# A change to a kernel

A Trainium2 kernel in raw Bass for eight cores. Each change is traced through the code before it is run; then its result is given, and at the end why.

## The inputs

From the reference program:

~~~python
D_MODEL = 1024
BATCH = 8
SEQ = 2048
DEPTH = 1
N_MEM = 256
D_MIX = D_MODEL
D_HGRN = D_MIX // 2
D_POOL = D_MIX - D_HGRN
HGRN_HEADS = 4
HGRN_HEAD_DIM = D_HGRN // HGRN_HEADS
CHUNK = 64
POOL_WINDOWS = (2, 4, 8, 16)
POOL_GROUPS = len(POOL_WINDOWS)
POOL_GROUP_DIM = D_POOL // POOL_GROUPS
D_IN_PROJ = 4 * D_HGRN + D_POOL
D_FF = ((8 * D_MODEL // 3 + 255) // 256) * 256
XA_HEADS = 4
XA_HEAD_DIM = D_MODEL // XA_HEADS
ALPHA = (2.0 * DEPTH) ** 0.25
BETA = (8.0 * DEPTH) ** -0.25
LN_EPS = 1e-5
RMS_EPS = 1e-6
def setup_inputs(seed: int = 0) -> dict:
    key = jax.random.key(seed)
    ks = jax.random.split(key, 26)
    L = DEPTH
    nrm = lambda k, shape, scale: jax.random.normal(k, shape, jnp.float32) * scale
    return {
        "x": nrm(ks[0], (BATCH, SEQ, D_MODEL), 1.0),
        "mem": nrm(ks[1], (BATCH, N_MEM, D_MODEL), 1.0),
        "w_ffn1_in": nrm(ks[2], (L, D_MODEL, 2 * D_FF), D_MODEL ** -0.5),
        "w_ffn1_out": nrm(ks[3], (L, D_FF, D_MODEL), BETA * D_FF ** -0.5),
        "ln1_g": 1.0 + nrm(ks[4], (L, D_MODEL), 0.02),
        "ln1_b": nrm(ks[5], (L, D_MODEL), 0.02),
        "w_mix_in": nrm(ks[6], (L, D_MODEL, D_IN_PROJ), D_MODEL ** -0.5),
        "hgrn_lb": nrm(ks[7], (L + 1, D_HGRN), 0.5),
        "hgrn_gnorm": 1.0 + nrm(ks[8], (L, HGRN_HEAD_DIM), 0.02),
        "pool_w": nrm(ks[9], (L, POOL_GROUPS, POOL_GROUP_DIM, POOL_GROUP_DIM), POOL_GROUP_DIM ** -0.5),
        "pool_scale": 1.0 + nrm(ks[10], (L, D_POOL), 0.1),
        "w_mix_out": nrm(ks[11], (L, D_MIX, D_MODEL), BETA * D_MIX ** -0.5),
        "ln2_g": 1.0 + nrm(ks[12], (L, D_MODEL), 0.02),
        "ln2_b": nrm(ks[13], (L, D_MODEL), 0.02),
        "xa_wq": nrm(ks[14], (L, D_MODEL, D_MODEL), D_MODEL ** -0.5),
        "xa_wk": nrm(ks[15], (L, D_MODEL, D_MODEL), D_MODEL ** -0.5),
        "xa_wv": nrm(ks[16], (L, D_MODEL, D_MODEL), BETA * D_MODEL ** -0.5),
        "xa_wo": nrm(ks[17], (L, D_MODEL, D_MODEL), BETA * D_MODEL ** -0.5),
        "ln3_g": 1.0 + nrm(ks[18], (L, D_MODEL), 0.02),
        "ln3_b": nrm(ks[19], (L, D_MODEL), 0.02),
        "w_ffn2_in": nrm(ks[20], (L, D_MODEL, 2 * D_FF), D_MODEL ** -0.5),
        "w_ffn2_out": nrm(ks[21], (L, D_FF, D_MODEL), BETA * D_FF ** -0.5),
        "ln4_g": 1.0 + nrm(ks[22], (L, D_MODEL), 0.02),
        "ln4_b": nrm(ks[23], (L, D_MODEL), 0.02),
    }
~~~

## The kernel

This version passes the check below. Parts that the changes do not touch are left out, as marked.

~~~python
from contextlib import ExitStack
import numpy as np
import concourse.bass as bass
import concourse.mybir as mybir
from concourse.bass_utils import run_bass_kernel_spmd
F32 = mybir.dt.float32
BF16 = mybir.dt.bfloat16
I32 = mybir.dt.int32
AF = mybir.ActivationFunctionType
ALU = mybir.AluOpType
AX = mybir.AxisListType
D = 1024
KC = 8
DFF = 2816
JC = 22
NMEM = 256
ALPHA = 2.0 ** 0.25
# ... lines 18 to 24 left out
S = 2048
NT = S // 128
TG = 512
F1 = 12.0
HT = 228.4
STEP = 3.46
YT = 4.75
# ... lines 32 to 34 left out
M0 = F1 + 2 * HT - PACE["lead"]
# ... lines 36 to 46 left out
HT2 = 40 * STEP2 + 16 * YT
MIX = dict(sc=-3.688, mask=-1.008, pm=1.775, add=3.666, mul=0.982, sb=7.196, o=4.872, osq=6.569, ostd=6.688, osg=2.552,
# ... lines 49 to 52 left out
LN = dict(mom=0.285, var=1.827, std=1.7, cen=3.588, nrm=6.78, nb=8.565, store=8.235, tr=11.686)
def t_ffn(f, half, s):
    if f == 0:
        return F1 + HT * half + (STEP * s if half or s > 3 else (-5.0, -2.4, 11.0, 11.8)[s])
    if half:
        return F2 + HT2 + STEP * s
    return F2 + FX[s] if s < 4 else F2 + STEP2 * (s - 4)
def t_y(g, nh):
    if g < 16 or g >= 48:
        f, i = (0, g) if g < 16 else (1, g - 48)
        return t_ffn(f, i // 8, 44) + (2 * (i % 8) + nh) * YT
    if g < 32:
        return t_tile(g - 16) + MIX["out"] + 1.8 * nh
    return t_a(g - 32) + ATT["out"] + 1.8 * nh
def t_res(g, nh):
    return t_y(g, nh) + (4.8 if g < 16 or g >= 48 else 1.75)
# ... lines 69 to 74 left out
SEQ = sorted(range(64), key=lambda g: t_y(g, 0))
AT = {g: n for n, g in enumerate(SEQ)}
def t_x(tt):
    if tt < 8:
        return (0.0, 1.0, 5.0, 6.0, 9.2, 9.6, 15.2, 15.6)[tt]
    return F1 + 105.0 + 7.0 * (tt - 8)
FIRST = ((0, 0, 2.5), (0, 1, 7.0), (1, 0, 8.0), (1, 1, 10.0), (2, 0, 15.0), (3, 0, 17.0), (2, 1, 23.0), (3, 1, 24.0))
def step(f, half, s):
    if (f, half) == (1, 0) and s < 8:
        return s % 4, s // 4
    return 2 * (s // 4) + s % 2, s // 2 % 2
def hslot(f, j):
    if f == 0 or j >= 12:
        return j
    return j + 8 if j < 4 else j - 4
def last_use(f, half, j):
    return max(s for s in range(44) if step(f, half, s)[0] == j)
PROJ_AT = dict(f=(0.922, 8.689, 8.227, 7.889), i=(13.675, 22.59, 23.323, 20.219), q=(33.534, 31.608, 34.035, 34.056),
               g=(25.598, 43.601, 44.871, 53.435), v=(45.622, 47.826, 42.212, 53.869))
PROJ = sorted([(kind, j, off) for kind, offs in PROJ_AT.items() for j, off in enumerate(offs)], key=lambda t: t[2])
MIXW = dict(tanh=2.283, log=12.566, log_h=-2.629, cum=16.346, cum_h=0.151, exp=22.126, exp_h=1.446, nexp=22.057, kd=19.87,
            kd_h=4.419, gl=17.547, g=25.861, kt=24.626, kt_h=12.333, qd=-0.33)
T_Q = [off for kind, j, off in PROJ if kind == "q"]
PREP = [("mt", ti) for ti in range(2)]
for kind1, kind2 in (("kt", "k2"), ("vt", "v2")):
    for hp in range(2):
        PREP += [(kind1, hp, dc) for dc in range(4)]
# ... lines 102 to 108 stand in the diff
        k = next(gen, None)
        if k is not None:
            heads.append((k, i, gen))
    while heads:
        head = min(heads, key=lambda t: t[:2])
        heads.remove(head)
        k = next(head[2], None)
        if k is not None:
            heads.append((k, head[1], head[2]))
def bank_table():
    plan = []
    for tt in range(NT):
        plan.append((t_x(tt), 4 + tt % 2, ("x", tt)))
    for f in range(2):
        for half in range(2):
            for s in range(44):
                plan.append((t_ffn(f, half, s), s % 2, ("gate", f, half, s)))
                plan.append((t_ffn(f, half, s) + STEP / 2, 2 + s % 2, ("up", f, half, s)))
# ... lines 127 to 132 stand in the diff
        for n, (kind, j, off) in enumerate(PROJ):
            plan.append((t_w(u) + off, n % 2, (kind, u, j)))
    for i in range(NT):
        b = t_tile(i)
        plan.append((b + MIX["sc"], PB["sc"], ("sc", i)))
        if i < NT - 1:
            plan.append((b + MIX["pm"], PB["pm"], ("pm", i)))
        plan.append((b + MIX["o"], PB["o"], ("o", i)))
        plan.append((b + MIX["pool"], PB["pool"], ("pool", i)))
    for i in range(NT):
        for hp in range(2):
            plan.append((t_a(i) + 1.75 * hp, PB["as1" if i < 8 else "as2"] + hp, ("as", i, hp)))
    count = [0] * 8
    table = {}
    for slot, bank, key in sorted(plan):
        table[key] = (bank, count[bank])
        count[bank] += 1
    return table
def build():
    nc = bass.Bass("TRN2", target_bir_lowering=False)
    def din(name, shape):
        return nc.dram_tensor(name, list(shape), F32, kind="ExternalInput").ap()
    x_d = din("x", [S, D])
    mem_d = din("mem", [NMEM, D])
    wf_in_d = [din("wf1_in", [JC, 128, KC * 256]), din("wf2_in", [JC, 128, KC * 256])]
    wf_out_d = [din("wf1_out", [128, JC * D]), din("wf2_out", [128, JC * D])]
# ... lines 159 to 164 left out
    wo_d = din("wo", [2, 128, 4 * D])
# ... lines 166 to 169 left out
    out_d = nc.dram_tensor("out", [S, D], F32, kind="ExternalOutput").ap()
# ... lines 171 to 176 left out
    with st:
        AW = 53200
        arena = st.enter_context(nc.sbuf_tensor("arena", [128, AW], F32))
        psb = [st.enter_context(nc.psum_tensor(f"ps{i}", [128, 512], F32))[:] for i in range(8)]
        sems = {}
        def sem(name):
            if name not in sems:
                sems[name] = st.enter_context(nc.semaphore(name))
            return sems[name]
        class Alloc:
            def __init__(self, base, end):
                self.off = base
                self.end = end
            def view(self, words, dt, shape):
                v = arena[:, self.off:self.off + words]
                if dt is not F32:
                    v = v.bitcast(dt)
                self.off += words
                assert self.off <= self.end, f"region overflow {self.off} {self.end}"
                if len(shape) == 2:
                    return v.rearrange("p (a b) -> p a b", a=shape[0])
                if len(shape) == 3:
                    return v.rearrange("p (a b c) -> p a b c", a=shape[0], b=shape[1])
                return v
            def f32(self, *shape):
                return self.view(int(np.prod(shape)), F32, shape)
            def bf16(self, *shape):
                return self.view(int(np.prod(shape)) // 2, BF16, shape)
        A = Alloc(0, AW)
        XT = A.bf16(KC, S)
        identB = A.bf16(128)
        zt = [A.f32(D) for _ in range(4)]
        nb = [A.bf16(D) for _ in range(2)]
        gain = A.f32(D)
        shift = A.f32(D)
        stat = [A.f32(4) for _ in range(4)]
# ... lines 213 to 218 stand in the diff
        lbt = A.f32(4)
        fsc = A.f32(4)
        fbi = A.f32(4)
        nfac = A.f32(4)
        scanmask = A.bf16(TG)
        P_WI = A.off
        P_SG = P_WI + 4096
        P_H = P_SG + 1024
        P_WO = P_H + 11264
        P_S = P_WO + 11264
        P_END = P_S + 9728
        assert P_END <= AW, P_END
        A = Alloc(P_WI, P_S)
        wi = [A.bf16(KC, 256) for _ in range(4)]
        sg = [A.f32(TG), A.f32(TG)]
        H = A.bf16(JC, 1024)
        wo = A.bf16(JC, D)
        A = Alloc(P_S, P_END)
# ... lines 237 to 240 left out
        A = Alloc(A.off - 2048, P_END)
        xb = [A.bf16(D) for _ in range(8)]
        A = Alloc(P_S, P_S + 4096)
        identF = A.f32(128)
        iotf = A.f32(128)
        ioti = arena[:, A.off:A.off + 128].bitcast(I32)
        A.off += 128
# ... lines 248 to 251 left out
        bstage = arena[:, A.off:A.off + 1152]
# ... lines 253 to 257 left out
        A = Alloc(P_END - 2048, P_END)
# ... lines 259 to 261 left out
        A = Alloc(P_WI, P_H)
# ... lines 263 to 265 left out
        A = Alloc(P_H, P_S)
# ... lines 267 to 269 left out
        P_E = A.off
        E = A.f32(4, TG)
        P_Q = A.off
        qd = [A.bf16(4, TG), qd1]
        P_K = A.off
        kd0 = A.bf16(4, TG)
        assert A.off == P_WO
# ... lines 277 to 281 left out
        bands = arena[:, A.off:A.off + 1152]
# ... lines 283 to 292 left out
        G = A.f32(4, NT)
        A = Alloc(P_S, P_END)
# ... lines 295 to 298 left out
        A = Alloc(P_S, P_END)
        K2 = A.bf16(KC, D)
        V2 = A.bf16(KC, D)
        A = Alloc(P_E, P_WO)
# ... lines 303 to 306 left out
        A = Alloc(P_WO + 18 * 512, P_S)
# ... lines 308 to 319 left out
        def ps(key):
            return psb[BANK[key][0]]
        def full(key):
            return sem(f"ps{BANK[key][0]}_full")
        def free(key):
            return sem(f"ps{BANK[key][0]}_free")
        def before(key):
            return BANK[key][1]
        def after(key):
            return BANK[key][1] + 1
        def bank_free(e, key):
            if before(key):
                e.wait_ge(free(key), before(key))
        def mm_chain(e, out, pairs):
            n = len(pairs)
            ins = None
            for i, (l, r) in enumerate(pairs):
                ins = e.matmul(out, l, r, start=(i == 0), stop=(i == n - 1))
            return ins
        def transposes(e, key, tiles):
            v = ps(key).bitcast(BF16)
            ins = None
            for n, src in enumerate(tiles):
# ... lines 343 to 346 left out
        def ln_gain_pool(e):
            for l, name in ((0, "0"), (1, "1"), (2, "2a"), (2, "2b"), (3, "3")):
                if name == "0":
                    yield F1 + 70.0
                    e.wait_ge(full(("up", 0, 0, 18)), after(("up", 0, 0, 18)))
# ... lines 352 to 354 left out
                else:
                    last = {"1": 15, "2b": 31, "3": 47}[name]
                    yield t_res(last, 1) + 9.0 if l < 3 else t_ffn(1, 0, 30)
                    e.wait_ge(sem("ln_out"), AT[last] + 1)
# ... lines 359 to 367 left out
        def z_load(e, n):
            g = SEQ[n]
            rows = slice((g % 16) * 128, (g % 16) * 128 + 128)
            return e.dma_start(out=zt[n % 4], in_=(x_d if g < 16 else res_d)[rows, :])
        def ln_load_sp(e):
            for n in range(64):
                g = SEQ[n]
                if n < 4:
                    if n % 2 == 0:
                        yield -100.0 + 1.5 * n
                        if n == 2:
                            e.wait_ge(sem("z_load0"), 16)
                        z_load(e, n).then_inc(sem(f"z_load{n % 4}"), 16)
                    continue
                yield max(t_y(g, 0) - 14.0, t_res(SEQ[n - 4], 1) + 6.3)
                e.wait_ge(sem(f"z_store{n % 4}"), 16 * (n // 4))
                nb_done(e, n - 4)
                z_load(e, n).then_inc(sem(f"z_load{n % 4}"), 16)
        def ln_load_act(e):
            for n in (1, 3):
                yield -101.5 + 1.5 * n
                if n == 3:
                    e.wait_ge(sem("z_load1"), 16)
                z_load(e, n).then_inc(sem(f"z_load{n % 4}"), 16)
# ... lines 392 to 399 stand in the diff
                for nh in range(2):
                    yield t_res(g, nh)
# ... lines 402 to 407 stand in the diff
            for nh in range(2):
                e.wait_ge(free(("y", g, nh)), after(("y", g, nh)))
        def nb_free(e, n):
            if n >= 2:
                xt_done(e, SEQ[n - 2])
# ... lines 413 to 418 stand in the diff
                        e.wait_ge(sem("ln_var"), n - 1)
# ... lines 420 to 429 stand in the diff
                s = stat[n % 4]
                e.wait_ge(sem("ln_var"), n + 1)
                e.tensor_scalar(s[:, 2:3], s[:, 1:2], LN_EPS, None, ALU.add).then_inc(sem("ln_st"), 1)
                e.wait_ge(sem("ln_st"), n + 1)
                e.tensor_tensor(s[:, 3:4], s[:, 2:3], mhalf[:, 0:1], ALU.pow).then_inc(sem("ln_rstd"), 1)
        def ln_norm_dve(e):
            for n, g in enumerate(SEQ):
                z = zt[n % 4]
                s = stat[n % 4]
                l = g // 16
                g_by, s_by, name = norm_of(g)
# ... lines 441 to 446 stand in the diff
                e.wait_ge(sem("ln_cen"), n + 1)
                e.wait_ge(sem(f"ln_shift{name}"), 16)
                e.scalar_tensor_tensor(z, z, s[:, 3:4], s_by, ALU.mult, ALU.add).then_inc(sem("ln_out"), 1)
                if l < 2:
                    yield r + LN["nb"]
                    e.wait_ge(sem("ln_out"), n + 1)
                    nb_free(e, n)
                    e.tensor_copy(nb[n % 2], z).then_inc(sem("ln_nb"), 1)
        def ln_nb_pool(e):
            for n, g in enumerate(SEQ):
                if g // 16 == 2:
                    yield t_res(g, 1) + LN["nb"]
                    e.wait_ge(sem("ln_out"), n + 1)
                    nb_free(e, n)
                    e.tensor_copy(nb[n % 2], zt[n % 4]).then_inc(sem("ln_nb_pool"), 1)
        def ln_tr_sp(e):
            for n, g in enumerate(SEQ):
                if g >= 48:
                    continue
                yield t_res(g, 1) + LN["tr"]
                nb_done(e, n)
                t0 = (g % 16) * 128
                e.dma_start_transpose(out=XT[:, :, t0:t0 + 128], in_=nb[n % 2]).then_inc(sem(f"xt{n % 2}"), 16)
        def xt_done(e, g):
            e.wait_ge(sem(f"xt{AT[g] % 2}"), 16 * (AT[g] // 2 + 1))
        def x_load_pool(e):
            for tt in range(4, NT):
# ... lines 474 to 477 left out
        def x_cast_dve(e):
            for tt in range(4):
                yield t_x(tt) - 0.5 - tt % 2
                e.wait_ge(sem(f"z_load{tt}"), 16)
                e.tensor_copy(xb[tt], zt[tt]).then_inc(sem("x_cast"), 1)
        def x_tr_pe(e):
            for tt in range(NT):
# ... lines 485 to 492 left out
                bank_free(e, key)
                transposes(e, key, [xb[tt % 8][:, c * 128:(c + 1) * 128] for c in range(KC)]).then_inc(full(key), 1)
        def x_xt_act(e):
            for tt in range(NT):
                if tt in (0, 1, 2, 3, 4, 6):
                    continue
# ... lines 499 to 501 left out
                e.activation(XT[:, :, tt * 128:(tt + 1) * 128], bank_bf16(key, KC), AF.Identity).then_inc(free(key), 1)
        def x_xt_dve(e):
            for tt in (0, 1, 2, 3, 4, 6):
                yield t_x(tt) + 1.0
                key = ("x", tt)
                e.wait_ge(full(key), after(key))
                e.tensor_copy(XT[:, :, tt * 128:(tt + 1) * 128], bank_bf16(key, KC)).then_inc(free(key), 1)
        def ffn_a_pe(e, f):
            for half in range(2):
                for s in range(4 if (f, half) == (0, 0) else 0, 44):
                    j, tg = step(f, half, s)
                    ld = half * JC + j
                    w = wi[ld % 4]
                    t0 = half * 1024 + tg * TG
                    yield t_ffn(f, half, s)
                    if s in (0, 4 if (f, half) == (1, 0) else 2):
                        for t in range(t0 // 128, t0 // 128 + 4):
                            if f == 0:
# ... lines 520 to 526 stand in the diff
                    mm_chain(e, ps(key), [(w[:, k, 0:128], XT[:, k, tok]) for k in range(KC)]).then_inc(full(key), 1)
                    yield t_ffn(f, half, s) + STEP / 2
                    key = ("up", f, half, s)
                    bank_free(e, key)
# ... lines 531 to 537 stand in the diff
                    key = (part, 0, 0, s)
# ... lines 539 to 545 stand in the diff
                                   [(wi[j][:, k, n * 128:(n + 1) * 128], XT[:, k, t0:t0 + 256]) for k in range(KC)])
                    if c:
                        ins.then_inc(full(key), 1)
        def ffn_silu_act(e, f):
            for half in range(2):
                for s in range(44):
                    yield t_ffn(f, half, s) + 1.9
                    n = half * 44 + s
                    key = ("gate", f, half, s)
                    e.wait_ge(full(key), after(key))
                    if n >= 2:
                        old = ("up", f, (n - 2) // 44, (n - 2) % 44)
                        e.wait_ge(free(old), after(old))
                    if f == 0 or half:
                        e.activation(sg[n % 2], ps(key), AF.Silu).then_inc(free(key), 1)
                    else:
                        if n == 0:
                            e.wait_ge(sem("m_qd"), 16)
                        e.activation(sg[n % 2], ps(key), AF.Tanh, scale=0.5).then_inc(sem("f_th"), 1)
        def ffn_h_dve(e, f):
            for half in range(2):
                for s in range(44):
                    yield t_ffn(f, half, s) + 3.7
                    n = half * 44 + s
                    j, tg = step(f, half, s)
                    gk, uk = ("gate", f, half, s), ("up", f, half, s)
                    factor = 0.5
                    if f == 1 and half == 0:
                        e.wait_ge(sem("f_th"), n + 1)
                        e.scalar_tensor_tensor(sg[n % 2], sg[n % 2], 1.0, ps(gk), ALU.add, ALU.mult).then_inc(free(gk), 1)
                        factor = 0.25
                    e.wait_ge(free(gk), after(gk))
                    e.wait_ge(full(uk), after(uk))
                    if half:
                        last = ("y", 48 * f + 7, 1)
                        e.wait_ge(full(last), after(last))
                    e.scalar_tensor_tensor(H[:, hslot(f, j), tg * TG:(tg + 1) * TG], sg[n % 2], factor, ps(uk), ALU.mult, ALU.mult).then_inc(
                        free(uk), 1)
        def ffn_out_pe(e, f):
            for i in range(NT):
                half, t0 = i // 8, (i % 8) * 128
                for nh in range(2):
                    key = ("y", 48 * f + i, nh)
                    yield t_y(48 * f + i, nh)
                    for last in range(40 + 2 * ((i % 8) // 4), 42 + 2 * ((i % 8) // 4)):
# ... lines 591 to 604 stand in the diff
                    ph, pj = (ld - 4) // JC, (ld - 4) % JC
                    s1 = last_use(f, ph, pj)
                    yield t_ffn(f, ph, s1) + 3.5
                    key = ("up", f, ph, s1)
                    e.wait_ge(full(key), after(key))
                e.dma_start(out=wi[ld % 4].rearrange("p k n -> p (k n)"), in_=wf_in_d[f][ld % JC]).then_inc(
                    sem(f"f{f}_wi{ld % 4}"), 16)
        def ffn_wo_pool(e, f):
            for j in range(JC):
                if f == 0:
                    yield F1 + 12.0 + 5.0 * j
                else:
                    yield F2 + 7.6 * j if j < 18 else max(t_res(47, 1), F2 + 130.0) + 7.6 * (j - 18)
                if f == 1 and j in (0, 18):
                    res_done(e, 31 if j == 0 else 47)
                e.dma_start(out=wo[:, j, :], in_=wf_out_d[f][:, j * D:(j + 1) * D]).then_inc(sem(f"f{f}_wo"), 16)
        LOADS = [("kt", 0), ("k2", 0), ("kt", 1), ("k2", 1), ("vt", 0), ("v2", 0), ("vt", 1), ("v2", 1), ("wv", 0)]
        LOAD_IN = [wk_d[0], wqT_d[0], wk_d[1], wqT_d[1], wv_d[0], wo_d[0], wv_d[1], wo_d[1], wvT_d]
# ... lines 623 to 625 left out
        def pieces_of(ld):
            return [p for p, piece in enumerate(PREP) if piece[0] != "mt" and load_of(piece) == ld]
        def prep_load_pool(e):
# ... lines 629 to 633 left out
            for ld in range(9):
                if ld < 2:
                    yield t_prep(0) - 28.0 + ld
                    e.wait_ge(sem("band_st"), 16)
                else:
                    last = ("prep", pieces_of(ld - 2)[-1])
                    yield t_prep(last[1]) + 1.0
                    e.wait_ge(full(last), after(last))
                e.dma_start(out=sw[ld % 2].rearrange("p (r e) -> p r e", e=2048),
                            in_=LOAD_IN[ld].rearrange("p (r e) -> p r e", e=2048)).then_inc(sem(f"prep_w{ld % 2}"), 16)
        def prep_pe(e):
            for p, piece in enumerate(PREP):
# ... lines 646 to 648 left out
                bank_free(e, key)
# ... lines 650 to 652 left out
                else:
                    ld = load_of(piece)
                    e.wait_ge(sem(f"prep_w{ld % 2}"), 16 * (ld // 2 + 1))
                    if kind in ("kt", "vt"):
                        e.wait_ge(free(("prep", 1)), after(("prep", 1)))
                    elif kind in ("k2", "v2"):
                        made = PREP.index(("kt" if kind == "k2" else "vt", piece[1] // 2, 3))
                        e.wait_ge(free(("prep", made)), after(("prep", made)))
                    if kind in ("kt", "vt"):
                        w = sw[ld % 2].rearrange("p (k n) -> p k n", k=KC)
                        dc = piece[2]
                        ins = mm_chain(e, ps(key)[:, :NMEM], [(w[:, k, dc * 128:(dc + 1) * 128], memT[:, k, :]) for k in range(KC)])
                    elif kind == "k2":
                        w = sw[ld % 2].rearrange("p (d n) -> p d n", d=4)
                        hl, cp = piece[1] % 2, piece[2]
                        for cc in range(2):
                            c = 2 * cp + cc
                            ins = mm_chain(e, ps(key)[:, cc * NMEM:(cc + 1) * NMEM],
                                           [(w[:, 2 * hl + dd, c * 128:(c + 1) * 128], kvT[:, 2 * hl + dd, :]) for dd in range(2)])
                    elif kind == "v2":
                        w = sw[ld % 2].rearrange("p (d n) -> p d n", d=4)
                        hl, mi, nh = piece[1] % 2, piece[2] // 2, piece[2] % 2
                        ins = mm_chain(e, ps(key), [(kvT[:, 2 * hl + dd, mi * 128:(mi + 1) * 128],
                                                     w[:, 2 * hl + dd, nh * 512:(nh + 1) * 512]) for dd in range(2)])
                    else:
                        w = sw[ld % 2].rearrange("p (g n) -> p g n", g=4)
                        c = piece[1]
                        e.wait_ge(sem("poolw_b"), 1)
                        for g2 in range(4):
                            ins = mm_chain(e, ps(key)[:, g2 * 128:(g2 + 1) * 128],
                                           [(w[:, g2, c * 128:(c + 1) * 128], poolw_b[:, g2 * 128:(g2 + 1) * 128])])
                ins.then_inc(full(key), 1)
        def prep_act(e):
            for p, piece in enumerate(PREP):
# ... lines 687 to 708 left out
                ins.then_inc(free(key), 1)
        def prep_store_sp(e):
            last = {}
            for p, piece in enumerate(PREP):
# ... lines 713 to 716 left out
            for (kind, n), p in sorted(last.items(), key=lambda t: t[1]):
                yield t_prep(p) + 2.5
                key = ("prep", p)
                e.wait_ge(free(key), after(key))
# ... lines 721 to 727 left out
        def const_pool(e):
# ... lines 729 to 739 left out
            yield F1 + 30.0
# ... lines 741 to 746 left out
            for g2, w in enumerate(POOL_W):
                yield F1 + 31.0 + g2
# ... lines 749 to 753 left out
                e.tensor_scalar(b0[:, g2, :], cwin[:, g2, :], 1.0 / w, None, ALU.mult).then_inc(sem("konst"), 1)
                e.wait_ge(sem("konst"), n + 2)
                e.tensor_tensor(bandA_s[:, g2, :], b0[:, g2, :], identF, ALU.subtract).then_inc(sem("konst"), 1)
            yield F1 + 40.0
            e.wait_ge(sem("konst"), 16)
            e.wait_ge(sem("rcw"), 8)
            e.tensor_tensor(b0, cwin, rcw, ALU.mult).then_inc(sem("konst"), 1)
            e.wait_ge(sem("konst"), 17)
            e.tensor_tensor(b0, b0, identF.unsqueeze(1).to_broadcast([128, 4, 128]), ALU.subtract).then_inc(sem("konst"), 1)
# ... lines 763 to 767 left out
            e.tensor_tensor(band0l_s, b0, b0b, ALU.subtract).then_inc(sem("konst"), 1)
            for g2, w in enumerate(POOL_W):
                yield F1 + 44.0 + g2
# ... lines 771 to 778 left out
            yield F1 + 50.0
# ... lines 780 to 783 left out
        def const_dve(e):
            yield F1 + 19.0
            e.wait_ge(sem("cols"), 16)
            e.tensor_tensor(lbt, cols[:, C_LBA:C_LBA + 4], cols[:, C_LBB:C_LBB + 4], ALU.subtract).then_inc(sem("lb"), 1)
            yield F1 + 30.0
            e.wait_ge(sem("lb_th"), 1)
            e.tensor_scalar(fsc, lbt, -0.25, 0.25, ALU.mult, ALU.add)
            e.tensor_scalar(fbi, lbt, 0.25, 0.75, ALU.mult, ALU.add)
            e.tensor_scalar(nfac, lbt, 0.25, -0.25, ALU.mult, ALU.add).then_inc(sem("lb"), 1)
            for g2, w in enumerate(POOL_W):
                yield F1 + 34.0 + g2
# ... lines 795 to 801 left out
            e.tensor_tensor(poolw_b, poolw_f, psc_b, ALU.mult).then_inc(sem("poolw_b"), 1)
        def const_act(e):
# ... lines 804 to 806 left out
            yield F1 + 20.0
            e.wait_ge(sem("lb"), 1)
            e.activation(lbt, lbt, AF.Tanh, scale=0.5).then_inc(sem("lb_th"), 1)
        def const_sp(e):
            yield -99.0
            e.dma_start(out=cols, in_=cols_d).then_inc(sem("cols"), 16)
            yield F1 + 60.0
# ... lines 814 to 825 left out
        def mix_load_pool(e):
            lastp = ("prep", len(PREP) - 1)
            for n, k in enumerate("fiqg"):
# ... lines 829 to 836 left out
            yield F1 + 2 * HT + 0.5
# ... lines 838 to 845 left out
            for nh in range(2):
                yield F1 + 2 * HT + 1.0 + nh
                e.dma_start(out=wmo[:, nh].rearrange("p k n -> p (k n)").rearrange("p (r e) -> p r e", e=2048),
                            in_=wmo_d[nh].rearrange("p (r e) -> p r e", e=2048)).then_inc(sem(f"mix_o{nh}"), 16)
        def att_load_pool(e):
            for kind, to, src, name, part in (("f", K2, k2_d, "k2", 0), ("i", V2, v2_d, "v2", 0), ("q", K2, k2_d, "k2", 1),
# ... lines 852 to 855 left out
                rows = slice(4 * part, 4 * part + 4)
                e.dma_start(out=to[:, rows, :].rearrange("p k n -> p (k n)"),
                            in_=src[:, part * 4096:(part + 1) * 4096]).then_inc(sem(name), 16)
        def mix_proj_pe(e):
            for u in range(4):
                for kind, j, off in PROJ:
                    yield t_w(u) + off
                    key = (kind, u, j)
                    if off == PROJ[0][2]:
# ... lines 865 to 867 left out
                    bank_free(e, key)
                    if kind in "fq":
                        tok = slice(u * TG, (u + 1) * TG)
                        pairs = [(wm[kind][:, k, j * 128:(j + 1) * 128], XT[:, k, tok]) for k in range(KC)]
                    else:
                        tok = slice(u * TG + j * 128, u * TG + (j + 1) * 128)
                        pairs = [(XT[:, k, tok], wm[kind][:, k, :]) for k in range(KC)]
                    mm_chain(e, ps(key), pairs).then_inc(full(key), 1)
        def mix_proj_act(e):
            for u in range(4):
                for kind, j, off in PROJ:
                    yield t_w(u) + off + MIXW["tanh"]
# ... lines 880 to 894 left out
                    elif kind == "g":
                        if n >= 4:
                            e.wait_ge(free(("o", n - 4)), after(("o", n - 4)))
# ... lines 898 to 902 left out
                    ins.then_inc(free(key), 1)
        def mix_log_act(e):
            for u in range(4):
                for h in range(4):
                    yield t_w(u) + MIXW["log"] + MIXW["log_h"] * h
                    e.wait_ge(free(("f", u, h)), after(("f", u, h)))
# ... lines 909 to 926 left out
        def mix_cum_dve(e):
            for u in range(4):
                for h in range(4):
# ... lines 930 to 936 left out
                    e.tensor_tensor_scan(C[:, h, :], scanmask, C[:, h, :], 0.0, ALU.mult, ALU.add).then_inc(sem("m_scan"), 1)
# ... lines 938 to 942 left out
                    e.tensor_tensor(first, first, last.rearrange("p (t c) -> p t c", c=2)[:, :, 0:1].to_broadcast([128, 4, 64]),
                                    ALU.subtract).then_inc(sem("m_cum"), 1)
        def mix_kd_dve(e):
            for u in range(4):
                for h in range(4):
# ... lines 948 to 954 left out
                    e.scalar_tensor_tensor(kd[u % 2][:, h, :], th[:, h, :], 1.0, C[:, h, :], ALU.subtract, ALU.mult).then_inc(
                        sem("m_kd"), 1)
        def mix_qd_dve(e):
            for u in range(4):
                for h in range(4):
# ... lines 960 to 962 left out
                    e.wait_ge(free(key), after(key))
# ... lines 964 to 967 left out
                    e.scalar_tensor_tensor(qd[u % 2][:, h, :], sq[n % 2], nfac[:, h:h + 1], E[:, h, :], ALU.mult,
                                           ALU.mult).then_inc(sem("m_qd"), 1)
        def mix_decay_pool(e):
            for u in range(4):
# ... lines 972 to 976 left out
                e.tensor_tensor(Gl, pairs[:, :, :, 0], pairs[:, :, :, 1], ALU.add).then_inc(sem("m_gl"), 1)
# ... lines 978 to 995 left out
        def mix_sc_pe(e):
            for i in range(NT):
                u, t0 = i // 4, (i % 4) * 128
# ... lines 999 to 1002 left out
                bank_free(e, key)
                for h in range(4):
                    e.matmul(ps(key)[0:64, h * 128:(h + 1) * 128], kd[u % 2][:, h, t0:t0 + 64], qd[u % 2][:, h, t0:t0 + 128],
                             start=True, stop=True)
                    ins = e.matmul(ps(key)[64:128, h * 128 + 64:(h + 1) * 128], kd[u % 2][:, h, t0 + 64:t0 + 128],
                                   qd[u % 2][:, h, t0 + 64:t0 + 128], start=True, stop=True)
                ins.then_inc(full(key), 1)
        def mix_mask_dve(e):
            for i in range(NT):
# ... lines 1012 to 1020 left out
                e.copy_predicated(sT[i % 2], mask.bitcast(I32).unsqueeze(1).to_broadcast([128, 4, 128]),
                                  ps(key).rearrange("p (a b) -> p a b", a=4)).then_inc(free(key), 1)
        def i_done(e, i):
            key = ("i", i // 4, i % 4)
            e.wait_ge(free(key), after(key))
        def mix_pm_pe(e):
            for i in range(NT - 1):
# ... lines 1028 to 1033 left out
                bank_free(e, key)
# ... lines 1035 to 1038 left out
        def mix_state_dve(e):
            for i in range(NT - 1):
                key = ("pm", i)
                yield t_tile(i) + MIX["add"]
# ... lines 1043 to 1048 left out
                e.tensor_tensor(Sf, Sf, ps(key).rearrange("p (a b) -> p a b", a=4), ALU.add).then_inc(free(key), 1)
                yield t_tile(i) + MIX["mul"]
                e.wait_ge(free(key), after(key))
                e.wait_ge(sem("m_g"), (i + 1) // 4 + 1)
                e.tensor_tensor(Sf, Sf, G[:, :, i + 1:i + 2].to_broadcast([128, 4, 128]), ALU.mult).then_inc(sem("m_smul"), 1)
        def mix_sb_pool(e):
            for i in range(NT - 1):
# ... lines 1056 to 1060 left out
        def mix_o_pe(e):
            for i in range(NT):
                u, t0 = i // 4, (i % 4) * 128
# ... lines 1064 to 1066 left out
                e.wait_ge(free(("sc", i)), after(("sc", i)))
# ... lines 1068 to 1072 left out
                bank_free(e, key)
                for h in range(4):
                    e.matmul(o[:, h * 128:(h + 1) * 128], sT[i % 2][:, h, :], itok[i % 6][:, h * 128:(h + 1) * 128],
                             start=(h == 0), stop=False, skip_group_check=True)
                for h in range(4):
                    ins = e.matmul(o[:, h * 128:(h + 1) * 128], qd[u % 2][:, h, t0:t0 + 128], Sb[i % 2][:, h, :],
                                   start=False, stop=(h == 3), skip_group_check=True)
                ins.then_inc(full(key), 1)
        def mix_osq_act(e):
            for i in range(NT):
# ... lines 1083 to 1092 left out
        def mix_orstd_pool(e):
            for i in range(NT):
# ... lines 1095 to 1099 left out
                e.tensor_scalar(o[:, 4:8], o[:, 0:4], RMS_EPS, None, ALU.add).then_inc(sem("m_oeps"), 1)
# ... lines 1101 to 1105 left out
                e.wait_ge(free(key), after(key))
                e.tensor_tensor(sgf[i % 4], sgf[i % 4], o[:, 8:12].unsqueeze(2).to_broadcast([128, 4, 128]), ALU.mult).then_inc(
                    sem("m_sgr"), 1)
        def mix_on_dve(e):
            for i in range(NT):
# ... lines 1111 to 1114 left out
                e.tensor_tensor(on[i % 2].rearrange("p (a b) -> p a b", a=4), ps(key).rearrange("p (a b) -> p a b", a=4),
                                sgf[i % 4], ALU.mult).then_inc(free(key), 1)
        def mix_on_sp(e):
            for i in range(NT):
                yield t_tile(i) + MIX["on_tr"]
                e.wait_ge(free(("o", i)), after(("o", i)))
                mt_free(e, i)
                e.dma_start_transpose(out=MT[i % 2][:, 0:4, :], in_=on[i % 2]).then_inc(sem(f"m_ont{i % 2}"), 16)
        def mix_gnorm_dve(e):
            for nh in range(2):
# ... lines 1125 to 1127 left out
                rows = wmo[:, nh, 0:4, :].rearrange("p k n -> p (k n)")
                e.tensor_scalar(rows, rows, cols[:, C_GN:C_GN + 1], None, ALU.mult).then_inc(sem("wmo_gn"), 1)
# ... lines 1130 to 1133 left out
        def mix_pool_pe(e):
            for i in range(NT):
# ... lines 1136 to 1138 left out
                e.wait_ge(free(vk), after(vk))
                if i == 0:
                    e.wait_ge(sem("bands"), 16)
                bank_free(e, key)
                for g2 in range(4):
                    out = ps(key)[:, g2 * 128:(g2 + 1) * 128]
                    ch = slice(g2 * 128, (g2 + 1) * 128)
                    if i == 0:
                        ins = mm_chain(e, out, [(vtok[0][:, ch], band0h[:, g2, :]), (vtok[0][:, ch], band0l[:, g2, :])])
                    else:
                        ins = mm_chain(e, out, [(vtok[i % 6][:, ch], bandA[:, g2, :]),
                                                (vtok[(i - 1) % 6][:, ch], bandB[:, g2, :])])
                ins.then_inc(full(key), 1)
        def mix_pool_act(e):
            for i in range(NT):
# ... lines 1154 to 1157 left out
                e.activation(MT[i % 2][:, 4:8, :], ps(key).rearrange("p (a b) -> p a b", a=4), AF.Identity).then_inc(free(key), 1)
        def mix_out_pe(e):
            for i in range(NT):
                for nh in range(2):
                    yield t_y(16 + i, nh)
                    key = ("y", 16 + i, nh)
                    e.wait_ge(sem(f"m_ont{i % 2}"), 16 * (i // 2 + 1))
                    e.wait_ge(free(("pool", i)), after(("pool", i)))
                    e.wait_ge(sem("wmo_gn"), nh + 1)
                    bank_free(e, key)
                    mm_chain(e, ps(key), [(MT[i % 2][:, k, :], wmo[:, nh, k, :]) for k in range(KC)]).then_inc(full(key), 1)
        def att_sc_pe(e):
            for i in range(NT):
                for hp in range(2):
# ... lines 1172 to 1175 left out
                    bank_free(e, key)
                    mm_chain(e, ps(key), [(XT[:, k, i * 128:(i + 1) * 128], K2[:, k, hp * 512:(hp + 1) * 512]) for k in range(KC)]).then_inc(
                        full(key), 1)
        def att_max_dve(e):
            for i in range(NT):
                a = astat[i % 2]
                for hp in range(2):
# ... lines 1183 to 1185 left out
                    if i >= 2:
                        e.wait_ge(free(("as", i - 2, hp)), after(("as", i - 2, hp)))
                    e.tensor_reduce(a[:, 4 + 2 * hp:6 + 2 * hp], ps(key).rearrange("p (a b) -> p a b", a=2), AX.X, ALU.max,
                                    negate=True).then_inc(sem("a_nmx"), 1)
        def att_exp_act(e):
            for i in range(NT):
                a = astat[i % 2]
                for h in range(4):
# ... lines 1194 to 1197 left out
                    if h == 0:
# ... lines 1199 to 1203 left out
                        if i == 8:
                            for k in ("o", "pool"):
                                e.wait_ge(full((k, 15)), after((k, 15)))
                            e.wait_ge(sem("m_smul"), NT - 1)
                            e.wait_ge(sem("m_sb"), NT - 1)
                    ins = e.activation(exps(i)[:, h, :], ps(key)[:, (h % 2) * NMEM:(h % 2 + 1) * NMEM], AF.Exp,
                                       bias=a[:, 4 + h:5 + h], accum_out=a[:, 8 + h:9 + h])
                    if h % 2:
                        ins.then_inc(free(key), 1)
        def att_rec_dve(e):
            for i in range(NT):
                a = astat[i % 2]
                yield t_a(i) + ATT["rec"]
                for hp in range(2):
                    e.wait_ge(free(("as", i, hp)), after(("as", i, hp)))
# ... lines 1219 to 1221 left out
        def att_norm_act(e):
            for i in range(NT):
# ... lines 1224 to 1229 left out
        def att_et_sp(e):
            for i in range(NT):
# ... lines 1232 to 1240 left out
        def att_out_pe(e):
            for i in range(NT):
                for nh in range(2):
                    yield t_y(32 + i, nh)
# ... lines 1245 to 1247 left out
                    bank_free(e, key)
                    mm_chain(e, ps(key), [(exps_t(i)[:, c, :], V2[:, c, nh * 512:(nh + 1) * 512]) for c in range(KC)]).then_inc(
# ... lines 1250 to 1255 left out
                  att_sc_pe(e), att_out_pe(e), ffn_a_pe(e, 1), ffn_out_pe(e, 1))
        @block.scalar
        def _(e):
            weave(ln_load_act(e), const_act(e), x_xt_act(e), ffn_silu_act(e, 0), prep_act(e),
                  mix_proj_act(e), mix_log_act(e), mix_exp_act(e), mix_decay_act(e), mix_osq_act(e), mix_pool_act(e),
                  att_exp_act(e), att_norm_act(e), ffn_silu_act(e, 1))
        @block.vector
        def _(e):
            weave(const_dve(e), x_cast_dve(e), x_xt_dve(e), ffn_h_dve(e, 0), ln_res_dve(e), ln_mom_dve(e), ln_norm_dve(e),
                  mix_cum_dve(e), mix_kd_dve(e), mix_qd_dve(e), mix_mask_dve(e), mix_state_dve(e), mix_on_dve(e), mix_gnorm_dve(e),
                  att_max_dve(e), att_rec_dve(e), ffn_h_dve(e, 1))
        @block.gpsimd
        def _(e):
            weave(ln_gain_pool(e), const_pool(e), x_load_pool(e), ffn_wi_pool(e, 0), ffn_wo_pool(e, 0), ln_stat_pool(e), ln_nb_pool(e), prep_load_pool(e),
                  mix_load_pool(e), att_load_pool(e), mix_decay_pool(e), mix_sb_pool(e), mix_orstd_pool(e),
                  ffn_wi_pool(e, 1), ffn_wo_pool(e, 1))
        @block.sync
        def _(e):
# ... lines 1274 to 1280 stand in the diff
    kc = K // 128
    a = w.reshape(kc, 128, nblk, width).transpose(2, 1, 0, 3)
    return np.ascontiguousarray(a.reshape(nblk, 128, kc * width))
def _blk_rows(w, nblk):
    K, N = w.shape
    kc = K // 128 // nblk
    a = w.reshape(nblk, kc, 128, N).transpose(0, 2, 1, 3)
    return np.ascontiguousarray(a.reshape(nblk, 128, kc * N))
def prep_weights(inp):
    f = lambda a: np.asarray(a, dtype=np.float32)
    out = {}
    for i, nm in ((1, "w_ffn1"), (2, "w_ffn2")):
        w_in = f(inp[nm + "_in"])[0]
        g = w_in[:, :DFF].reshape(KC, 128, JC, 1, 128)
        u = w_in[:, DFF:].reshape(KC, 128, JC, 1, 128)
        blk = np.concatenate([g, u], axis=3).transpose(2, 1, 0, 3, 4).reshape(JC, 128, KC * 256)
        out[f"wf{i}_in"] = np.ascontiguousarray(blk)
# ... lines 1298 to 1305 left out
    out["wo"] = _blk_rows(f(inp["xa_wo"])[0], 2)
# ... lines 1307 to 1319 left out
def kernel(**inputs):
# ... lines 1321 to 1328 left out
    for b in range(B):
# ... lines 1330 to 1332 left out
        in_maps.append(m)
    res = run_bass_kernel_spmd(nc, in_maps, core_ids=list(range(B)))
    return np.stack([np.asarray(r["out"], dtype=np.float32) for r in res.results], axis=0)
~~~

## The check

Each version is built for the chip and then run in the instruction-level simulator with its race detector on. The run must end, and the outputs must be finite and agree with the reference within bounds. A version can fail by a data race, a semaphore race, a deadlock, NaN or inf, wrong values, a read of memory that it has not written, or a refusal by the build. The simulator fills memory that was never written with NaN and refuses most reads of bytes that still belong to an earlier tile.

## Change 1, to the kernel above

~~~diff
--- before.py
+++ after.py
@@ -102,7 +102,7 @@
         PREP += [(kind2, 2 * hp + hl, n) for hl in range(2) for n in range(4)]
 PREP += [("wv", c) for c in range(8)]
 def t_prep(p):
-    return F1 + 168.0 + 3.5 * p
+    return F1 + 168.0 + YT * min(p, 13) + 3.5 * max(p - 13, 0)
 def weave(*streams):
     heads = []
     for i, gen in enumerate(streams):
@@ -127,6 +127,7 @@
     for g in range(64):
         for nh in range(2):
             plan.append((t_y(g, nh), 6 + nh, ("y", g, nh)))
+    plan.append((t_y(63, 1), 4, ("ylast", 0)))
     for p in range(len(PREP)):
         plan.append((t_prep(p), 4 + p % 2, ("prep", p)))
     for u in range(4):
@@ -213,6 +214,7 @@
         moments = [A.f32(12) for _ in range(2)]
         ostat = [A.f32(12) for _ in range(2)]
         astat = [A.f32(16) for _ in range(2)]
+        moments4 = arena[:, A.off - 32:A.off - 8]
         mhalf = A.f32(4)
         warm = A.f32(4)
         cols = A.f32(NCOLS)
@@ -392,8 +394,14 @@
         def ln_store_sp(e):
             for n, g in enumerate(SEQ):
                 yield t_res(g, 1) + LN["store"]
+                rows = slice((g % 16) * 128, (g % 16) * 128 + 128)
+                if n == 63:
+                    for c in range(2):
+                        e.wait_ge(sem("ln_out"), n + 1 + c)
+                        e.dma_start(out=out_d[rows, 512 * c:512 * c + 512], in_=zt[n % 4][:, 512 * c:512 * c + 512]).then_inc(
+                            sem(f"z_store{n % 4}"), 16)
+                    continue
                 e.wait_ge(sem("ln_out"), n + 1)
-                rows = slice((g % 16) * 128, (g % 16) * 128 + 128)
                 e.dma_start(out=(out_d if g >= 48 else res_d)[rows, :], in_=zt[n % 4]).then_inc(sem(f"z_store{n % 4}"), 16)
         def ln_res_dve(e):
             for n, g in enumerate(SEQ):
@@ -402,6 +410,19 @@
                     key = ("y", g, nh)
                     cs = slice(nh * 512, nh * 512 + 512)
                     e.wait_ge(sem(f"z_load{n % 4}"), 16 * (n // 4 + 1))
+                    if (n, nh) == (63, 1):
+                        z = zt[n % 4][:, 512:768]
+                        k = ("ylast", 0)
+                        e.wait_ge(full(k), after(k))
+                        e.scalar_tensor_tensor(z, z, ALPHA, ps(k)[:, 0:256], ALU.mult, ALU.add).then_inc(free(k), 1)
+                        e.wait_ge(free(k), after(k))
+                        e.bn_stats(moments4[:, 12:18], z).then_inc(sem("ln_mom"), 1)
+                        z = zt[n % 4][:, 768:1024]
+                        e.wait_ge(full(key), after(key))
+                        e.scalar_tensor_tensor(z, z, ALPHA, ps(key)[:, 0:256], ALU.mult, ALU.add).then_inc(free(key), 1)
+                        e.wait_ge(free(key), after(key))
+                        e.bn_stats(moments4[:, 18:24], z).then_inc(sem("ln_mom"), 1)
+                        continue
                     e.wait_ge(full(key), after(key))
                     e.scalar_tensor_tensor(zt[n % 4][:, cs], zt[n % 4][:, cs], ALPHA, ps(key), ALU.mult, ALU.add).then_inc(free(key), 1)
         def res_done(e, g):
@@ -413,6 +434,14 @@
         def ln_mom_dve(e):
             for n, g in enumerate(SEQ):
                 for nh in range(2):
+                    if n == 63:
+                        if nh == 0:
+                            yield t_res(g, 0) + LN["mom"]
+                            e.wait_ge(free(("y", g, 0)), after(("y", g, 0)))
+                            for c in range(2):
+                                e.bn_stats(moments4[:, 6 * c:6 * c + 6], zt[n % 4][:, 256 * c:256 * c + 256]).then_inc(
+                                    sem("ln_mom"), 1)
+                        continue
                     yield t_res(g, nh) + LN["mom"]
                     e.wait_ge(free(("y", g, nh)), after(("y", g, nh)))
                     if n >= 2:
@@ -420,10 +449,10 @@
                     e.bn_stats(moments[n % 2][:, 6 * nh:6 * nh + 6], zt[n % 4][:, nh * 512:nh * 512 + 512]).then_inc(
                         sem("ln_mom"), 1)
                 yield t_res(g, 1) + LN["var"]
-                e.wait_ge(sem("ln_mom"), 2 * n + 2)
+                e.wait_ge(sem("ln_mom"), 2 * n + (2 if n < 63 else 4))
                 if n >= 4:
                     e.wait_ge(sem("ln_out"), n - 3)
-                e.bn_aggr(stat[n % 4][:, 0:2], moments[n % 2]).then_inc(sem("ln_var"), 1)
+                e.bn_aggr(stat[n % 4][:, 0:2], moments[n % 2] if n < 63 else moments4).then_inc(sem("ln_var"), 1)
         def ln_stat_pool(e):
             for n, g in enumerate(SEQ):
                 yield t_res(g, 1) + LN["std"]
@@ -441,6 +470,15 @@
                 r = t_res(g, 1)
                 yield r + LN["cen"]
                 e.wait_ge(sem("ln_rstd"), n + 1)
+                if n == 63:
+                    for c in range(2):
+                        cs = slice(512 * c, 512 * c + 512)
+                        e.scalar_tensor_tensor(z[:, cs], z[:, cs], s[:, 0:1], g_by[:, cs], ALU.subtract, ALU.mult).then_inc(
+                            sem("ln_cen"), 1)
+                        e.wait_ge(sem("ln_cen"), n + 1 + c)
+                        e.scalar_tensor_tensor(z[:, cs], z[:, cs], s[:, 3:4], s_by[:, cs], ALU.mult, ALU.add).then_inc(
+                            sem("ln_out"), 1)
+                    continue
                 e.wait_ge(sem(f"ln_gain{name}"), 16)
                 e.scalar_tensor_tensor(z, z, s[:, 0:1], g_by, ALU.subtract, ALU.mult).then_inc(sem("ln_cen"), 1)
                 yield r + LN["nrm"]
@@ -520,7 +558,7 @@
                                 e.wait_ge(free(("x", t)), after(("x", t)))
                             else:
                                 xt_done(e, 32 + t)
-                    e.wait_ge(sem(f"f{f}_wi{ld % 4}"), 16 * (ld // 4 + 1))
+                    e.wait_ge(sem(f"f{f}_wi{ld % 4}"), 16 * (ld // 4 + (0 if (f, ld % 4) == (0, 0) else 1)))
                     tok = slice(t0, t0 + TG)
                     key = ("gate", f, half, s)
                     bank_free(e, key)
@@ -531,7 +569,16 @@
                     mm_chain(e, ps(key), [(w[:, k, 128:256], XT[:, k, tok]) for k in range(KC)]).then_inc(
                         full(key), 1)
         def ffn_first_pe(e):
-            for s, c, at in FIRST:
+            for half in range(2):
+                for n, part in enumerate(("gate", "up")):
+                    yield FIRST[0][2] + 0.2 * half + 0.1 * n
+                    for t in range(2):
+                        e.wait_ge(free(("x", t)), after(("x", t)))
+                    e.wait_ge(sem(f"f0_wi0{'ab'[half]}"), 16)
+                    for k in range(4 * half, 4 * half + 4):
+                        e.matmul(ps((part, 0, 0, 0))[:, 0:256], wi[0][:, k, n * 128:(n + 1) * 128], XT[:, k, 0:256],
+                                 start=(k == 0), stop=(k == 7), skip_group_check=True)
+            for s, c, at in FIRST[1:]:
                 tg, j = s // 2, s % 2
                 t0 = tg * TG + c * 256
                 for n, part in enumerate(("gate", "up")):
@@ -539,7 +586,7 @@
                     yield at + 0.5 * n
                     for t in range(t0 // 128, t0 // 128 + 2):
                         e.wait_ge(free(("x", t)), after(("x", t)))
-                    e.wait_ge(sem(f"f0_wi{j}"), 16)
+                    e.wait_ge(sem("f0_wi1" if j else "f0_wi0b"), 16)
                     if c == 0:
                         bank_free(e, key)
                     ins = mm_chain(e, ps(key)[:, c * 256:c * 256 + 256],
@@ -591,14 +638,27 @@
                         e.wait_ge(free(("up", f, half, last)), after(("up", f, half, last)))
                     e.wait_ge(sem(f"f{f}_wo"), 16 * JC)
                     bank_free(e, key)
+                    if (f, i, nh) == (1, NT - 1, 1):
+                        bank_free(e, ("ylast", 0))
+                        for k, n0 in ((("ylast", 0), 512), (key, 768)):
+                            mm_chain(e, ps(k)[:, 0:256],
+                                     [(H[:, hslot(f, j), t0:t0 + 128], wo[:, j, n0:n0 + 256]) for j in range(JC)]).then_inc(full(k), 1)
+                        continue
                     mm_chain(e, ps(key), [(H[:, hslot(f, j), t0:t0 + 128], wo[:, j, nh * 512:(nh + 1) * 512]) for j in range(JC)]).then_inc(
                         full(key), 1)
         def ffn_wi_pool(e, f):
             for ld in range(2 * JC):
+                if (f, ld) == (0, 0):
+                    yield -100.0
+                    for q in range(2):
+                        part = slice(1024 * q, 1024 * q + 1024)
+                        e.dma_start(out=wi[0].rearrange("p k n -> p (k n)")[:, part], in_=wf_in_d[0][0][:, part]).then_inc(
+                            sem(f"f0_wi0{'ab'[q]}"), 16)
+                    continue
                 if ld < 4:
                     yield (-100.0, -98.0, -81.5, -79.5)[ld] if f == 0 else F2 + WI2[ld]
                     if f == 0 and ld == 1:
-                        e.wait_ge(sem("f0_wi0"), 16)
+                        e.wait_ge(sem("f0_wi0b"), 16)
                     if f == 1:
                         e.wait_ge(sem("m_kd"), 16)
                 else:
@@ -1274,7 +1334,7 @@
             weave(const_sp(e), ln_load_sp(e), ln_store_sp(e), ln_tr_sp(e), prep_store_sp(e),
                   mix_kt_sp(e), mix_on_sp(e), att_et_sp(e))
             for b in range(4):
-                e.wait_ge(sem(f"z_store{b}"), 16 * 16)
+                e.wait_ge(sem(f"z_store{b}"), 16 * (16 + b // 3))
     return nc
 def _blk_cols(w, nblk, width):
     K, N = w.shape
~~~

### Trace

1. Hunks in order.
 - `t_prep`: the first 13 gaps become YT = 4.75.
 - `bank_table`: adds ("ylast", 0) on bank 4.
 - `moments4`: 24 words of existing arena.
 - `ln_store_sp`: n = 63 stored in two halves on z_store3.
 - `ln_res_dve`: (63, 1) split into two 256-column pieces with their bn_stats.
 - `ln_mom_dve`: n = 63 makes two 256-column stats, then aggregates 24 words after ln_mom reaches 2n+4.
 - `ln_norm_dve`: n = 63 in two halves; ln_cen and ln_out each gain one.
 - `ffn_a_pe`: f0_wi0 count lowered by one load.
 - `ffn_first_pe`: the first group is split over k; wait names change.
 - `ffn_out_pe`: the last group becomes two chains.
 - `ffn_wi_pool`: load 0 split onto f0_wi0a and f0_wi0b.
 - Final wait: z_store3 goes to 17*16.

2. `t_prep`. PREP has 2 + 24 + 24 + 8 = 58 pieces. Piece 57 moves from F1+367.5 to F1+168+61.75+154 = F1+383.75. Does the bank order stay consistent? The x tiles end on banks 4/5 at F1+154, before F1+168. The mixer begins near F1+456.8 less PACE["lead"], whose value is left out. Gaps between pieces only grow or stay at 3.5, so a k2 piece waiting on `free(("prep", made))` has at least the old distance. Prep loads from `ld` = 2 on are placed from `t_prep(last[1]) + 1.0` and move along. Load 8 goes at t_prep(41)+1 = F1+328.75.

3. Could the later prep close a cycle through Pool? `mix_load_pool` uses `lastp`, but its yield is left out. If it were fixed near the old F1+368, Pool would sit until PE reaches piece 57. Load 8 is already issued by then. The last f=0 wi load, ld 43, waits on half 1, j = 17, s = 35, at about F1+353, also earlier. The y groups from F1+380 use DVE for bank release, and half 0's statistics are long past. No printed line forms a cycle.

4. The ylast bank. Its slot is t_y(63,1), the largest in the plan, so it sorts last on bank 4. PE does `bank_free(e, ("ylast", 0))`, which waits for every earlier release of bank 4. Nothing comes after it, so no later count shifts. PE writes output columns 512:768 into ylast and 768:1024 into bank 7 columns 0:256. DVE reads `ps(k)[:, 0:256]` into z 512:768 and `ps(key)[:, 0:256]` into z 768:1024. Columns agree. Each chain has its own start and stop in its own bank, so the bit clearing that the Trainium skill's PSUM page describes cannot touch the other. DVE reads bank 4 only after its full, while PE writes bank 7, so there is no bank collision.

5. `moments4`. At its line A.off is just past `astat` (2 x 16 words). Slice off-32 to off-8 is astat[0] and the first 8 words of astat[1], not fresh space. Is ACT still using astat? The first write there follows `free(("y", 63, 0))`, hence PE's y chain, hence ffn_a_pe for f=1, which did `xt_done(e, 32 + t)` up to tile 15. That transpose follows ln_out of g=47, whose y came from att_out_pe on tile 15's transposed exps. These are the last products of the exp and normalise steps that use astat. The waits in att_et_sp are left out, but the data path runs through them. ACT works in order, so tile 14's reads precede. The alias is dead by then.

6. ln_mom counts. n = 0..62 give 126. For n = 63 there are two in ln_mom_dve and two in ln_res_dve, making 130 = 2*63+4. Are the first two issued before the wait? They yield at t_res(63,0)+0.285; the others sit at t_res(63,1), 4.75 later; the aggregate is at t_res(63,1)+1.827. All are on DVE, so the queue order supports it. Each bn_stats is behind a wait on the free that its producer incremented, which matters because the Trainium skill's VectorE page warns that the drain does not make a same-engine read after write safe. The four 6-word records fill 0:24, each for 256 elements, so equal weights hold. stat[3] reuse is still guarded by `ln_out >= 60`.

7. Normalisation at n = 63. The skipped waits are on ln_gain3 and ln_shift3. DVE met both for earlier l = 3 rows, and the same tiles are read. First trip: ln_cen goes to 64, the wait is 64, ln_out to 64. Second: ln_cen 65, wait 65, ln_out 65. The rstd wait reaches back through the variance to all four bn_stats, so z is complete and no longer read before it is overwritten.

8. Store. SP waits for ln_out 64 and stores columns 0:512, then 65 and 512:1024. Can a single 16 be mistaken? z_store3 receives 15 whole stores plus two: 272. The only wait after the pair is `16 * (16 + b // 3)`, 272 for b = 3 and 256 for the others. A total of all increments is unambiguous, which answers the shared-semaphore warning on the DMA page of the Trainium skill.

9. First weight load. wi[0] is 8 x 256 = 2048 elements per partition. Part a is 0:1024, k 0..3; part b is k 4..7. PE at 2.5/2.6 waits for a and uses k 0..3; at 2.7/2.8 it waits for b and uses k 4..7. Gate is in bank 0, up in bank 2, so the open chains do not share a bank. `start` is set only at k = 0. The columns 256:512 group, whose start clears the whole bank's bits, comes at 7.0 in the same generator, after k = 7. Omitting bank_free is harmless: these are the first entries in banks 0 and 2, with count 0. The full increment still comes from the c = 1 trip.

10. f0_wi0 now. ffn_a_pe begins at s = 4, j = 2, so ld = 0 never reaches its wait. ld = 4 gives 16*1, after one increment; ld = 24 gives 6, after loads 4, 8, 12, 16, 20, 24; ld = 40 gives 10. Is any old name left? ld = 1 waits on f0_wi0b, and FIRST trips use f0_wi1 or f0_wi0b. Load 4 overwrites wi[0] after `full(("up", 0, 0, 2))`, behind PE's waits on both parts, so part a is ordered although Pool never waits on it. f=1 keeps its own names and counts. x_load_pool's lines are left out and cannot be checked for the old name.

11. Nothing found fails. The riskiest access is bn_stats into moments4 over astat, closed by `xt_done(e, 32 + t)` ahead of the second FFN. Next is the split chain over k, closed by `f0_wi0b` and separate banks. What remains is unseen waits affected by the later prep or the reduced f0_wi0 count. The forecast is a pass.

Verdict before the run: it passes the check (chance of passing: 87 in 100).

### Result

The version passed the check. It also gave the right result on a Trainium2 chip.

## Why change 1 passed

A near version failed with a data race:

~~~text
PsumBankConflict: PSUM bank conflict (core 0): DVE READ(ps7) and the earlier PE WRITE(ps7) both use PSUM bank 7, partitions 0-31, and nothing orders them: the earlier instruction is PE instruction #6561 and engine DVE is only synchronized with PE instructions through #6540.
Prior Instruction I-8362 :  PE Matmult out=[dt.float32@ps7_set+256:[[512, 128], [1, 256]]] in=[dt.bfloat16@arena_set+85648:[[106400, 128], [1, 256]], dt.bfloat16@arena_set+63248:[[106400, 128], [1, 128]]] start_tensor_calc=False stop_tensor_calc=False tile_size=(128, 128) tile_position=(0, 0) 
[cut]
~~~

From that version to this one:

~~~diff
--- before.py
+++ after.py
@@ -128,4 +128,5 @@
         for nh in range(2):
             plan.append((t_y(g, nh), 6 + nh, ("y", g, nh)))
+    plan.append((t_y(63, 1), 4, ("ylast", 0)))
     for p in range(len(PREP)):
         plan.append((t_prep(p), 4 + p % 2, ("prep", p)))
@@ -412,11 +413,12 @@
                     if (n, nh) == (63, 1):
                         z = zt[n % 4][:, 512:768]
-                        e.wait_ge(sem("y_last"), 1)
-                        e.scalar_tensor_tensor(z, z, ALPHA, ps(key)[:, 0:256], ALU.mult, ALU.add).then_inc(sem("res_last"), 1)
-                        e.wait_ge(sem("res_last"), 1)
+                        k = ("ylast", 0)
+                        e.wait_ge(full(k), after(k))
+                        e.scalar_tensor_tensor(z, z, ALPHA, ps(k)[:, 0:256], ALU.mult, ALU.add).then_inc(free(k), 1)
+                        e.wait_ge(free(k), after(k))
                         e.bn_stats(moments4[:, 12:18], z).then_inc(sem("ln_mom"), 1)
                         z = zt[n % 4][:, 768:1024]
                         e.wait_ge(full(key), after(key))
-                        e.scalar_tensor_tensor(z, z, ALPHA, ps(key)[:, 256:512], ALU.mult, ALU.add).then_inc(free(key), 1)
+                        e.scalar_tensor_tensor(z, z, ALPHA, ps(key)[:, 0:256], ALU.mult, ALU.add).then_inc(free(key), 1)
                         e.wait_ge(free(key), after(key))
                         e.bn_stats(moments4[:, 18:24], z).then_inc(sem("ln_mom"), 1)
@@ -638,9 +640,8 @@
                     bank_free(e, key)
                     if (f, i, nh) == (1, NT - 1, 1):
-                        for c in range(2):
-                            n0 = 512 + 256 * c
-                            mm_chain(e, ps(key)[:, 256 * c:256 * c + 256],
-                                     [(H[:, hslot(f, j), t0:t0 + 128], wo[:, j, n0:n0 + 256]) for j in range(JC)]).then_inc(
-                                sem("y_last") if c == 0 else full(key), 1)
+                        bank_free(e, ("ylast", 0))
+                        for k, n0 in ((("ylast", 0), 512), (key, 768)):
+                            mm_chain(e, ps(k)[:, 0:256],
+                                     [(H[:, hslot(f, j), t0:t0 + 128], wo[:, j, n0:n0 + 256]) for j in range(JC)]).then_inc(full(k), 1)
                         continue
                     mm_chain(e, ps(key), [(H[:, hslot(f, j), t0:t0 + 128], wo[:, j, nh * 512:(nh + 1) * 512]) for j in range(JC)]).then_inc(
~~~

The riskiest place is the last output group, where DVE starts on columns 512:768 while PE is still computing 768:1024. The rule that the message reports as broken is that two engines may not touch one bank and quadrant together, even at disjoint columns.

The near version put both chains in `ps(key)`, bank 7, at `256 * c`. DVE waited only for `y_last`, raised by the first chain. The message fits: DVE was synchronized through PE #6540, and the unordered write #6561 lands at `ps7_set+256`. Each chain has 22 matmuls, so if #6540 ends the first chain, #6561 is the 21st of the second. The part of the message shown does not print the DVE instruction; it is likely the `scalar_tensor_tensor` reading `ps(key)[:, 0:256]`.

Here `plan.append((t_y(63, 1), 4, ("ylast", 0)))` moves the first chain to bank 4. DVE reads it after `full(k)` while PE fills bank 7, and reads bank 7 only after `full(key)`. `bank_free(e, ("ylast", 0))` holds PE until earlier users of bank 4 have released it; no later entry on that bank follows. Before change 1 a single chain filled the group, so the wait on `full(key)` covered the whole bank.

The trace in hindsight. The forecast was right. Step 4 decided it: "DVE reads bank 4 only after its full, while PE writes bank 7, so there is no bank collision."

The recount agrees: 58 pieces, F1+383.75 for piece 57, F1+328.75 for load 8, 130 counts of `ln_mom`, 272 on `z_store3`, and 6 for `ld` 24.

Steps 2, 3, 5 and 10 leaned partly on left-out lines: the value of `PACE["lead"]`, the yield in `mix_load_pool`, the waits in `att_et_sp`, and `x_load_pool`. The pass settles that the later prep closes no cycle and that no hidden `f0_wi0` wait hangs in this build.

To carry over. When an accumulation group is split so that a reader starts on its first part early, check that the part still being written lies in another PSUM bank or quadrant, not merely in other columns. Check too that the borrowed bank's earlier users have released it.
